# A change to a kernel

A Trainium2 kernel in Tile. Each change is traced through the code before it is run; then its result is given, and at the end why.

## The inputs

From the reference program:

~~~python
D_MODEL = 1024
BATCH = 1
SEQ = 256
DEPTH = 2
GRID_W = 64
CTX_LEN = 256
MIX_HALF = D_MODEL // 2
RET_HEADS = 4
RET_DV = MIX_HALF // RET_HEADS
RET_DK = RET_DV // 2
RET_DECAY_BASE = 5
GLA_HEADS = 4
GLA_DV = MIX_HALF // GLA_HEADS
GLA_DK = GLA_DV // 2
GLA_GATE_RANK = 16
GLA_GATE_TAU = 16.0
SCAN_CHUNK = 64
RET_QK = RET_HEADS * RET_DK
RET_V = RET_HEADS * RET_DV
GLA_QK = GLA_HEADS * GLA_DK
GLA_V = GLA_HEADS * GLA_DV
EVEN_SPLITS = (RET_QK, RET_QK, RET_V, RET_V, GLA_QK, GLA_QK, GLA_V, GLA_V, 2 * GLA_GATE_RANK)
EVEN_PROJ = 2 * RET_QK + 2 * RET_V + 2 * GLA_QK + 2 * GLA_V + 2 * GLA_GATE_RANK
ATT_HEAD_DIM = 64
ATT_Q_HEADS = D_MODEL // ATT_HEAD_DIM
ATT_GROUP = 4
ATT_KV_HEADS = ATT_Q_HEADS // ATT_GROUP
WINDOW = 128
ATT_BLOCK = 128
ATT_QW = ATT_Q_HEADS * ATT_HEAD_DIM
ATT_KVW = ATT_KV_HEADS * ATT_HEAD_DIM
ATT_PROJ = ATT_QW + 2 * ATT_KVW
ROPE_BASE = 10000.0
D_FF = 4 * D_MODEL
DEEPNORM_ALPHA = (2.0 * DEPTH) ** 0.25
LN_EPS = 1e-5
RMS_EPS = 1e-6
def setup_inputs(seed=0):
    out = dict(first_inputs(seed))
    for name, value in second_inputs(seed + 1).items():
        if name != "x":
            out[name + "_2"] = value
    return out
def setup_inputs(seed=0):
    import zlib
    import numpy as np
    out = dict(_drawn_inputs(seed))
    spreads = {}
    factors = {'ev_gla_gk_b': 8.0,
     'ev_gla_norm_g': 8.0,
     'od_sink': 8.0,
     'norm1_g_2': 4.004,
     'norm2_g_2': 7.382,
     'lb_logits_2': 7.178,
     'rec_out_g_2': 8.0,
     'q_norm_g_2': 8.0,
     'k_norm_g_2': 8.0,
     'idx_k_norm_g_2': 6.263,
     'idx_k_norm_b_2': 7.14,
     'attn_out_g_2': 8.0,
     'b_rg_2': 8.0,
     'b_re_2': 28.753}
    for name, (base, spread) in spreads.items():
        noise = np.random.default_rng([zlib.crc32(name.encode()), seed]).standard_normal(out[name].shape)
        drawn = base * np.exp(spread * noise) if base else spread * noise
        out[name] = __import__('jax').numpy.asarray(drawn.astype(out[name].dtype))
    for name, factor in factors.items():
        out[name] = (out[name] * factor).astype(out[name].dtype)
    return out
~~~

## The kernel

This version passes the check below. Parts that the changes do not touch are left out, as marked.

~~~python
import math
from contextlib import ExitStack
import numpy as np
import concourse.bass as bass
import concourse.tile as tile
from concourse import mybir
F32 = mybir.dt.float32
F32R = mybir.dt.float32r
BF = mybir.dt.bfloat16
I32 = mybir.dt.int32
AF = mybir.ActivationFunctionType
OP = mybir.AluOpType
AX = mybir.AxisListType
PS = bass.MemoryType.PSUM
# ... lines 15 to 21 stand in the diff
    f = np.float32
    c = {}
    c["ident"] = np.eye(128)
    le = (i[:, None] <= i[None, :]).astype(f)
    ge = (i[:, None] >= i[None, :]).astype(f)
    c["gla_f"] = np.concatenate([le - le[:, 63:64], le, 1 - le], 1) / 16
# ... lines 28 to 38 left out
    pos = np.where(d[:, None] < 32, (tok // 64)[None, :], (tok % 64)[None, :]).astype(f)
    ang = (pos * inv[d % 16][:, None]).astype(f)
# ... lines 41 to 43 left out
    pm = np.zeros((128, 128), f)
# ... lines 45 to 54 left out
    for h in (64, 32, 16, 8, 4, 2, 1):
        base = (i // (2 * h)) * 2 * h
        last = base + h - 1
        second = i > last
        a = i[:, None]
        m_ = np.where(second[None, :], (a > last[None, :]) & (a <= i[None, :]), (a > i[None, :]) & (a <= last[None, :]))
        lev.append(m_)
        msk.append((base[:, None] == base[None, :]) & ~second[:, None] & second[None, :])
    msk.append(np.eye(128))
# ... lines 64 to 66 left out
    adm = np.where(ch[None, :] <= ch[:, None], 0, NEG)
# ... lines 68 to 71 left out
    bk = np.where(r > 0, 16, 0) + np.where(n < 8, n, big)
    oh = np.zeros((128, 384), f)
    oh[bk, np.arange(384)] = 1
    c["buck"] = oh
    c["anti"] = np.eye(128)[::-1]
    c["lt"] = (i[:, None] < i[None, :]).astype(f)
    c["slot"] = np.broadcast_to(i[None, :], (128, 128))
    c["tie"] = np.broadcast_to(np.tile(4.0 - np.arange(4), 8)[None, :], (128, 32))
# ... lines 80 to 87 stand in the diff
    mc[5] = u
    mcb = np.broadcast_to(mc.reshape(1, 96 + 32)[:, :96], (128, 96))
    own = np.stack([(i[:, None] < np.array(PAIR_H)[None, :]), (i[:, None] >= np.array(PAIR_H)[None, :])], 2)
    c["moe"] = np.concatenate([mcb, own.reshape(128, 16).astype(f)], 1)
    return {k: np.ascontiguousarray(v, dtype=f) for k, v in c.items()}
CONSTS = shape_constants()
COFF = {}
_o = 0
for _k, _v in CONSTS.items():
    COFF[_k] = (_o, _v.shape[1])
    _o += _v.shape[1]
NCONST = _o
def const_array():
    return np.concatenate([CONSTS[k] for k in COFF], axis=1)
def emit(tc, I, out, taps=None, stop=None):
# ... lines 103 to 105 left out
    def nm(p):
        cnt[0] += 1
        return f"{p}{cnt[0]}"
    pe, ve, ac, po, sy = nc.tensor, nc.vector, nc.scalar, nc.gpsimd, nc.sync
    cp = st.enter_context(tc.tile_pool(name="const", bufs=1))
    wr = st.enter_context(tc.tile_pool(name="wraw", bufs=5))
    wh = st.enter_context(tc.tile_pool(name="whi", bufs=4))
    wl = st.enter_context(tc.tile_pool(name="wlo", bufs=4))
# ... lines 114 to 119 left out
    def pst(tag, shape=(128, 512)):
        return psum["pool"].tile(list(shape), F32, name=nm(tag + "_"), tag=tag, bufs=psum["tags"][tag])
    dp = st.enter_context(tc.tile_pool(name="dram", bufs=1, space=DR))
    ap_ = st.enter_context(tc.tile_pool(name="act", bufs=1))
    def tap(name, ap):
        if taps and name in taps:
            sy.dma_start(taps[name], ap)
# ... lines 127 to 137 left out
    def mt(tag, shape=(128, 512), dt=F32):
        pool, bufs, _ = misc[tag]
        return pool.tile(list(shape), dt, name=nm(tag + "_"), tag=tag, bufs=bufs)
    def t2(dt=F32, shape=(128, 512)):
        return mt("t2", shape, dt)
# ... lines 143 to 148 left out
    misc_tags(0, t2=8, ro=4, md=6, e2=3, t1=8)
    def t4(dt=F32, shape=(128, 1024)):
        return ap_.tile(list(shape), dt, name=nm("t4_"), tag="b4", bufs=NB["b4"])
    def sm(shape=(128, 16), dt=F32):
        return ap_.tile(list(shape), dt, name=nm("sm_"), tag="sm", bufs=NB["sm"])
    def mmps(shape=(128, 512)):
        return pst("g", shape)
    def xps(shape=(128, 512)):
        return pst("x", shape)
    psum_tags(g=4, x=4)
    CT = {}
    def cload(names, eng=None):
        for n in names:
            o, w = COFF[n]
            CT[n] = cp.tile([128, w], F32, name="c_" + n)
# ... lines 164 to 191 left out
    def rsqrt(o, i, eps, scale=None):
# ... lines 193 to 197 left out
    def act(o, i, fn, **k):
        return ac.activation(o, i, fn, **k)
    def split(src, hi, lo, heng=None, leng=None):
# ... lines 201 to 205 left out
    def wload(src):
        k, f = src.shape[1], src.shape[2]
        r = wr.tile([128, 2048], F32, name=nm("wr_"), tag="wr")
        v = r[:, :k * f].rearrange("p (k f) -> p k f", k=k)
        sy.dma_start(v, src)
        return v
    def wsplit(v, pairs=False, lengs=(None,), own=None):
        nk, f = v.shape[1], v.shape[2]
        per = min(nk, 1024 // f)
        o = []
        for p in range(0, nk, per):
            h = own() if own else wh.tile([128, 1024], F32R, name=nm("wh_"), tag="wh")
            l = own() if own else wl.tile([128, 1024], F32R, name=nm("wl_"), tag="wl")
            h, l = [x_[:, :per * f].rearrange("p (k f) -> p k f", k=per) for x_ in (h, l)]
            src = v[:, p:p + per]
            if pairs:
                for a in range(2):
                    split(src.rearrange("p k (a i d) -> p a k i d", a=2, i=4)[:, a],
                          h.rearrange("p k (i a d) -> p a k i d", a=2, i=4)[:, a],
                          l.rearrange("p k (i a d) -> p a k i d", a=2, i=4)[:, a])
            else:
                split(src, h, l, leng=lengs[p // per % len(lengs)])
            o += [(h[:, j], l[:, j]) for j in range(per)]
        return o
    def h4(dt=F32R):
        return ap_.tile([128, 1024], dt, name=nm("h4_"), tag="b4", bufs=NB["b4"])
    class Opnd:
        def __init__(self, ntok, nk=8):
# ... lines 234 to 243 left out
        def span(self, k, nk, c0, c1):
            g, j = divmod(k, self.per)
            return self._v(self.hi[g])[:, j:j + nk, c0:c1], self._v(self.lo[g])[:, j:j + nk, c0:c1]
        def __getitem__(self, k):
            return self.pair(k)
    def kview(w2d, k0, nk, c0, ncol):
        return w2d[k0 * 128:(k0 + nk) * 128, c0:c0 + ncol].rearrange("(k p) f -> p k f", p=128)
    HF = (slice(0, 512), slice(512, 1024))
    def c128(c):
        return slice(c * 128, (c + 1) * 128)
    def mm3(ps, ah, al, bh, bl, start, stop):
        pe.matmul(ps, ah, bh, start=start, stop=False)
        pe.matmul(ps, ah, bl, start=False, stop=False)
        pe.matmul(ps, al, bh, start=False, stop=stop)
    def gemm_f(w2d, c0, ncol, aT, ntok, evac, pairs=False, mid=None):
        nm_ = ncol // 128
        ps = [mmps((128, ntok)) for _ in range(nm_)]
        for half in range(2):
# ... lines 262 to 273 left out
    def mm_t(ps, aT, tsl, k, w, start, stop, cs=slice(None)):
# ... lines 275 to 279 left out
        ps = {t: mmps((128, ncol)) for t in toks}
        for half in range(2):
# ... lines 282 to 289 left out
    act(csil, crow, AF.Exp, scale=-1.0)
    ve.tensor_scalar(csil, csil, 1.0, None, op0=OP.add)
# ... lines 292 to 302 left out
    MOD = [(I["w_mod"][0], cT1, I["b_mod"][0], 2), (I["w_mod"][1], cT1, I["b_mod"][1], 2),
# ... lines 304 to 311 left out
    def mods_ev(i, blk, ps_of=xps):
        w2d, cT, _, _ = MOD[i]
        ev = biases.pop((i, blk), None) or bias_in(i, blk)
        ps = ps_of((128, 128))
        for half in range(2):
# ... lines 317 to 331 left out
    def mods_steps(blocks):
        def one_k(S, k):
            i, blk, n = S["of"]
            w2d, cT, _, _ = MOD[i]
# ... lines 336 to 345 left out
        def sum_up(S):
            i, blk, n = S["of"]
            ps = xps((128, 128))
            for a in range(4):
                for r in range(n):
                    pe.matmul(ps[32 * a:32 * a + 32, :], oneh[:, r], S["s"][r][:, c128(a)], start=r == 0, stop=r == n - 1,
                              skip_group_check=True, tile_position=(0, 32 * a))
# ... lines 353 to 355 left out
        def turn(S):
            i, blk, n = S["of"]
            if blk not in (4, 5, 10, 11):
                mods_col(i, blk, S["ev"])
        P = Q = None
        for i, blk in blocks:
            S = {"of": (i, blk, 2 if i == 0 or (i == 1 and blk < 4) else 1)}
# ... lines 363 to 391 left out
        hi, lo = dst.span(k, nk, c0, c0 + n)
        split(hv, hi, lo, heng=ve)
    def transpose_in(srcs, dst, c0, sc, bi, ks=range(0, 8, 2)):
# ... lines 395 to 406 left out
    W = I["ev_w_in"][0]
# ... lines 408 to 413 left out
        w2d, cT, b, _ = MOD[0]
        ev, ps = md(), xps((128, 128))
# ... lines 416 to 418 left out
        for half in range(2):
            w = wr.tile([128, 4, 512], F32, name=nm("wr_"), tag="wr")
# ... lines 421 to 468 left out
    act(u, ex, AF.Identity, scale=-1.0, bias=one)
    act(lg, u, AF.Ln)
    ve.tensor_scalar(mk, u, 1.0, None, op0=OP.is_equal)
# ... lines 472 to 511 left out
        sq = t2()
        po.tensor_tensor(sq, o, o, op=OP.mult)
        ss = sm((128, 4))
# ... lines 515 to 527 left out
        ps = xps()
        for a in range(4):
            pe.transpose(ps[:, c128(a)], y[:, c128(a)], ident)
        hi, lo = yT[kchunk]
# ... lines 532 to 553 left out
    ps = xps()
# ... lines 555 to 579 left out
    gemm_f(W, 1536, 512, hT, 512, ev_f(qb, kb, 0.125, 1.0), mid=low_gates)
# ... lines 581 to 651 left out
    for h_, (o, ss) in enumerate(heads):
# ... lines 653 to 660 left out
    dec, att = {}, {}
    def ret_decay(head):
        lf, lb = lg[:, head:head + 1], lg[:, 4 + head:5 + head]
        D = t4()
# ... lines 665 to 689 left out
        att[head] = Ax, Ac
# ... lines 691 to 699 left out
    for h_, (o, ss) in enumerate(heads):
# ... lines 701 to 707 left out
    ps = xps((128, 64))
# ... lines 709 to 711 left out
    def sc_bias(i, j, cs, cb, name, nrow=2):
        s_ = cp.tile([128, nrow, 8], F32, name=name + "s")
        b_ = cp.tile([128, nrow, 8], F32, name=name + "b")
# ... lines 715 to 721 left out
    def brow1024(src_ap, eng=None):
        t_ = t4()
        (eng or po).dma_start(t_, bass.AP(tensor=src_ap.tensor, offset=src_ap.offset, ap=[[0, 128], [1, 1024]]))
# ... lines 725 to 735 left out
        po.tensor_tensor(z, z, rows[0], op=OP.mult)
        po.tensor_tensor(z, z, rows[1], op=OP.add)
# ... lines 738 to 747 left out
        for _ in range(n):
# ... lines 749 to 768 left out
    ps = {t: mmps() for t in (2, 3, 0, 1)}
    for half in (1, 0):
# ... lines 771 to 778 left out
    for half in (1, 0):
        for k, x_ in enumerate(wsplit(wload(kview(Wo, half * 4, 4, 512, 512)))):
# ... lines 781 to 799 left out
        hi, lo = hid[j]
        split(s, hi, lo)
    W1, W2 = I["mlp_w1"][0], I["mlp_w2"][0]
# ... lines 803 to 811 left out
        ps = mmps()
# ... lines 813 to 817 left out
    ps = [mmps() for _ in range(4)]
# ... lines 819 to 903 left out
    po.dma_start(sinkr, bass.AP(tensor=I["od_sink"].tensor, offset=I["od_sink"].offset, ap=[[0, 128], [1, 16]]))
    nsink = cp.tile([128, 16], F32, name="nsink")
    for cb in range(2):
        ve.tensor_scalar(nsink[:, cb * 8:cb * 8 + 8].rearrange("p (m h) -> p m h", h=2),
                         sinkr[:, cb * 8:cb * 8 + 8].rearrange("p (h m) -> p m h", h=2), -1.0, None, op0=OP.mult)
    W = I["od_w_qkv"][0]
    def rope(raw, dst):
        ps = xps((128, 256))
        pe.matmul(ps, CT["perm"], raw, start=True, stop=True)
        tmp = t1()
# ... lines 914 to 943 left out
    for cb in range(2):
        def ev_q(m, ps, cb=cb):
# ... lines 946 to 955 left out
    T_ = [dict() for _ in pairs]
    def a_scores(i):
        cb, tq, m = pairs[i]
        s_ = T_[i]["s"] = pst("s", (128, 2, 512))
        qs = slice(m * 256 + tq * 128, m * 256 + tq * 128 + 128)
        ks = slice(cb * 512, cb * 512 + 512)
# ... lines 962 to 969 left out
        cb, tq, m = pairs[i]
# ... lines 971 to 976 left out
        s_, nmx = T_[i]["s"], T_[i]["nmx"]
        e, den = t4(), sm((128, 4))
# ... lines 979 to 996 left out
        cb, tq, m = pairs[i]
# ... lines 998 to 1036 left out
    W = I["od_w_out"][0]
    def od_out(cb, half):
        r = wr.tile([128, 2048], F32, name=nm("wr_"), tag="wr")
# ... lines 1040 to 1049 left out
    for cb in range(2):
# ... lines 1051 to 1064 left out
    W1, W2 = I["mlp_w1"][1], I["mlp_w2"][1]
# ... lines 1066 to 1086 left out
            sB2 = cp.tile([128, 8], F32, name="sB2")
# ... lines 1088 to 1129 left out
        for hf in range(2):
# ... lines 1131 to 1134 left out
        ss = sm((128, 1))
# ... lines 1136 to 1139 left out
    def x2_chain(a):
        zz, w_ = x2[a], t4()
        tmp = [e2(), e2()] if a == 0 else [xsq[:, hf] for hf in HF]
        bs, mv = sm((128, 2, 6)), sm((128, 2))
        for hf in range(2):
# ... lines 1145 to 1150 left out
        ss = rms_rows(zz, w_ if a else xsq)
# ... lines 1152 to 1160 left out
    W = I["w_in_2"][0]
# ... lines 1162 to 1185 left out
    def ev_qk(dst, cc):
        def f(t, ps):
            sq = t2()
            act(sq, ps, AF.Square)
            ss = sm((128, 8))
# ... lines 1191 to 1194 left out
            def turn():
                p2 = xps((128, 4, 128))
                for m in range(4):
                    pe.transpose(p2[:, m], sq[:, m * 128:(m + 1) * 128], ident)
                act(dst.rearrange("p (m n) -> p m n", m=4)[:, :, t * 128:(t + 1) * 128], p2, AF.Copy,
                    scale=colp[:, cc:cc + 1])
            later.append(turn)
        return f
    PROJ = [("t", 512, ev_rf), ("f", 0, ev_rq), ("t", 1536, ev_rg), ("t", 1024, ev_to(vv)),
            ("f", 3584, ev_iq), ("t", 2048, ev_qk(aqT, 0)), ("t", 2560, ev_qk(akT, 1)), ("t", 3072, ev_to(av))]
    pw, pp = {}, {}
    def p_split(n):
        if n < 2 * len(PROJ):
            g, half = divmod(n, 2)
            kind, c0, _ = PROJ[g]
            src = kview(W, half * 4, 4, c0, 512) if kind == "t" else kview(W, 0, 8, c0 + half * 256, 256)
            pw[n] = wsplit(wload(src), lengs=(po, po) if n == 1 else (ve, po))
    def p_step(n):
        p_split(n + 1)
        g, half = divmod(n, 2)
        kind, c0, evac = PROJ[g]
# ... lines 1216 to 1240 left out
    misc_tags(0, t2=10, t1=5)
# ... lines 1242 to 1246 left out
    o_, w_ = COFF["hl"]
# ... lines 1248 to 1262 left out
    ps = xps((72, 256))
# ... lines 1264 to 1270 left out
    for t in range(2):
        ps = xps((128, 72))
# ... lines 1273 to 1283 left out
        def turn(t=t, n_=n_):
            ps2 = xps((128, 128))
            pe.transpose(ps2, n_, ident)
            act(ikT[:, t * 128:(t + 1) * 128], ps2, AF.Identity, scale=colp[:, 2:3], bias=colp[:, 3:4])
# ... lines 1288 to 1290 left out
        ps = xps((128, 4, 128))
# ... lines 1292 to 1297 left out
    for t in range(2):
        act(ft[t], ft[t], AF.Ln)
        hi, lo = t2(F32R), t2(F32R)
# ... lines 1301 to 1311 left out
    ps = xps((8, 384))
# ... lines 1313 to 1319 left out
    U = [dict() for _ in range(8)]
    def h_decay(u):
        h, t = divmod(u, 2)
        D = U[u]
        pc = pst("c", (128, 2, 512))
        for hf, rhs in ((0, hlA[:, 0:512]), (1, hlB if t else hlA[:, 512:1024])):
# ... lines 1326 to 1335 left out
    def h_scores(u):
        h, t = divmod(u, 2)
        D = U[u]
        ps = pst("s", (128, 8, 128))
# ... lines 1340 to 1351 left out
    def h_out(u):
        h, t = divmod(u, 2)
        D = U[u]
# ... lines 1355 to 1363 left out
    def scores(tq):
        nk = 128 * (tq + 1)
        sc, work = t1()[:, :nk], t1()[:, :nk]
        scw[tq] = sc, work
        per = 512 // nk
        groups = [[2 * (j + i) + o for j in range(per)] for i in range(0, 4, per) for o in range(2)]
        for gi, grp in enumerate(groups):
# ... lines 1371 to 1377 left out
            for j, hh in enumerate(grp):
                first = admt[:, 0:128] if tq == 0 else admt[:, 128:384]
# ... lines 1380 to 1382 left out
    def top8(tq, rnd):
        sc, work = scw[tq]
        src = work if rnd else sc
# ... lines 1386 to 1393 left out
    for u in range(10):
# ... lines 1395 to 1413 left out
        if u == 5:
            biases.update({b_: bias_in(*b_) for b_ in fills})
        if u == 6:
            Bt = [t4(), t4()]
            for h in range(8):
                b_ = btab[h, :]
                po.dma_start(Bt[h // 4][:, (h % 4) * 256:(h % 4) * 256 + 256],
                             bass.AP(tensor=b_.tensor, offset=b_.offset, ap=[[1, 128], [1, 256]]))
    for a in rounds:
        top8(*a)
# ... lines 1424 to 1448 stand in the diff
    def up_in(wn, srcs):
        got = [[], []]
        for half in range(2):
# ... lines 1452 to 1474 stand in the diff
        act(sq, O[t], AF.Square)
        ss = sm((128, 4))
        ve.tensor_reduce(ss, sq.rearrange("p (a b) -> p a b", a=4), axis=AX.X, op=OP.add)
        rsqrt(ss, ss, 1e-6, 1.0 / 128)
        for h in range(4):
            ve.scalar_tensor_tensor(sq[:, c128(h)], O[t][:, c128(h)], ss[:, h:h + 1],
                                    rgs[:, t * 512 + h * 128:t * 512 + h * 128 + 128], op0=OP.mult, op1=OP.mult)
        out_T(sq, 0, t)
    pairs = [(tq, m) for tq in (1, 0) for m in range(4)]
    T_ = [dict() for _ in pairs]
    den = {tq: sm((128, 8)) for tq in range(2)}
    oo = {}
    def d_scores(i):
        tq, m = pairs[i]
        nk = 128 * (tq + 1)
        T_[i]["s"] = []
        for hd in range(2):
            s_ = pst("s", (128, nk))
            T_[i]["s"].append(s_)
            pr = slice(64 * hd, 64 * hd + 64)
            hh = 2 * m + hd
            pe.matmul(s_, aqT[pr, m * 256 + tq * 128:m * 256 + tq * 128 + 128], akT[pr, m * 256:m * 256 + nk],
                      start=True, stop=False, skip_group_check=True)
# ... lines 1498 to 1500 left out
    def d_max(i):
        nmx = T_[i]["nmx"] = sm((128, 2))
        for hd in range(2):
            ve.tensor_reduce(nmx[:, hd:hd + 1], T_[i]["s"][hd], axis=AX.X, op=OP.max, negate=True)
    def d_exp(i):
        tq, m = pairs[i]
        s_, nmx = T_[i]["s"], T_[i]["nmx"]
        e = T_[i]["e"] = t2(F32, (128, 2, 128 * (tq + 1)))
        for hd in range(2):
            act(e[:, hd], s_[hd], AF.Exp, bias=nmx[:, hd:hd + 1], accum_out=den[tq][:, 2 * m + hd:2 * m + hd + 1])
    def d_turn(i):
        tq, m = pairs[i]
        pt = T_[i]["pt"] = pst("t", (128, 2, tq + 1, 128))
# ... lines 1514 to 1516 left out
    def d_evac(i):
        tq, m = pairs[i]
        pT = T_[i]["pT"] = t2(F32, (128, 2, tq + 1, 128))
        act(pT.rearrange("p a b c -> p (a b c)"), T_[i]["pt"].rearrange("p a b c -> p (a b c)"), AF.Copy)
    def d_av(i):
        tq, m = pairs[i]
        if m == 0:
            oo[tq] = pst("o", (128, 8, 64))
        for hd in range(2):
            hh = 2 * m + hd
# ... lines 1527 to 1559 stand in the diff
    ac.dma_start(brt[:, 0:4], bass.AP(tensor=I["b_rg_2"].tensor, offset=I["b_rg_2"].offset, ap=[[0, 128], [1, 4]]))
# ... lines 1561 to 1566 stand in the diff
            pe.matmul(ps, bB2[:, k:k + 1].to_broadcast([128, 128]), wg[:, k], start=k == 0, stop=k == 7)
        ve.tensor_add(brt, brt, ps)
    d_scores(0)
    d_max(0)
    for i in range(9):
# ... lines 1572 to 1580 left out
            d_av(i - 1)
        if i < 8:
            d_turn(i)
        if i in (0, 1):
            rec_out(1 - i)
        if i == 6:
            router_in()
# ... lines 1588 to 1600 stand in the diff
            early["w3_2"] = up_in("w3_2", pair0)
            early["w2_2"] = down_in(pair0)
    x3 = x2
    def x3_add(t, cb):
# ... lines 1605 to 1611 stand in the diff
            pe.transpose(ps[:, j], x3[t][:, c128(4 * cb + j)], ident)
        xT = t2(F32, (128, 4, 128))
        act(xT, ps, AF.Copy)
        if cb == 0:
            lps[t] = pst("t" if t else "o", (128, 20))
        for j in range(4):
            pe.matmul(lps[t], xT[:, j], wgs[:, 4 * cb + j], start=cb + j == 0, stop=cb + j == 4)
    def rms_in(t):
        ss = cp.tile([128, 4], F32, name=f"rr{t}")
        sq = t4()
        for hf in range(2):
            act(sq[:, HF[hf]], x3[t][:, HF[hf]], AF.Square, accum_out=ss[:, hf:hf + 1])
        ve.tensor_tensor(ss[:, 2:3], ss[:, 0:1], ss[:, 1:2], op=OP.add)
        rr[t] = ss[:, 2:3]
        return rsqrt(ss[:, 2:3], ss[:, 2:3], 1e-6, 1.0 / 1024)
    def parts_in(t):
        hi, lo = xhl[t] = h4(), h4()
        a = act(hi, x3[t], AF.Copy, scale=rr[t])
        ve.scalar_tensor_tensor(lo, x3[t], rr[t], hi.bitcast(F32), op0=OP.mult, op1=OP.subtract)
        return a
    def late(after, fn):
        with ExitStack() as es:
            for i_ in after:
                es.enter_context(tc.issue_after(i_.ins))
# ... lines 1636 to 1657 stand in the diff
        return
    R_ = t2()
    off = 0
    def shaped(v, shape):
        if len(shape) == 2:
            return v.rearrange("p (a b) -> p a b", a=shape[0])
        if len(shape) == 3:
            return v.rearrange("p (a b c) -> p a b c", a=shape[0], b=shape[1])
        return v
    def rv(*shape):
        nonlocal off
        n = int(np.prod(shape))
        v = R_[:, off:off + n]
        off += n
        return shaped(v, shape)
    tie = CT["tie"][:, 0:8].rearrange("p (a b) -> p a b", a=2)
    places, keys, room, sign, base, number = [CT["moe"][:, 16 * j:16 * j + 16] for j in range(6)]
    own = CT["moe"][:, 96:112].rearrange("p (a b) -> p a b", a=8)
    lgt = rv(2, 20)
    for t in (1, 0):
        ve.scalar_tensor_tensor(lgt[:, t], lps[t], rr[t], brt, op0=OP.mult, op1=OP.add)
    gm, g_oh, tm2 = rv(2, 1), rv(2, 4), rv(2, 1)
    def first_max(src, oh, mx):
        ve.tensor_reduce(mx, src, axis=AX.X, op=OP.max)
        ve.tensor_tensor(oh, src, mx.to_broadcast([128, 2, 4]), op=OP.is_equal)
        ve.tensor_tensor(oh, oh, tie, op=OP.mult)
        ve.tensor_reduce(tm2, oh, axis=AX.X, op=OP.max)
        return ve.tensor_tensor(oh, oh, tm2.to_broadcast([128, 2, 4]), op=OP.is_equal)
    gl = lgt[:, :, 0:4]
    first_max(gl, g_oh, gm)
    em = rv(2, 4, 4)
    ein = rv(2, 4)
    ve.tensor_tensor(em, lgt[:, :, 4:20].rearrange("p t (g e) -> p t e g", g=4),
                     g_oh[:, :, None, :].to_broadcast([128, 2, 4, 4]), op=OP.mult)
    ve.tensor_reduce(ein, em, axis=AX.X, op=OP.add)
    oh1, oh2, m1, m2, en2 = rv(2, 4), rv(2, 4), rv(2, 1), rv(2, 1), rv(2, 4)
# ... lines 1694 to 1700 stand in the diff
    late((aft1,), lambda: parts_in(0))
# ... lines 1702 to 1712 stand in the diff
    ve.scalar_tensor_tensor(key, ps[:, 2], 32.0, keys, op0=OP.mult, op1=OP.add)
# ... lines 1714 to 1751 stand in the diff
    ve.tensor_tensor(big[:, 0], pm, number[:, None, :].to_broadcast([128, 16, 16]), op=OP.mult)
    ve.tensor_reduce(eid, big[:, 0], axis=AX.X, op=OP.add)
    ei = cp.tile([128, 16], I32, name="ei")
    ve.tensor_copy(ei, eid)
    def placed(dst, src):
        ve.tensor_tensor(big, pm[:, None].to_broadcast([128, 2, 16, 16]), src[:, :, None, :].to_broadcast([128, 2, 16, 16]), op=OP.mult)
# ... lines 1758 to 1766 stand in the diff
    act(eg, eg, AF.Exp)
    ve.tensor_reduce(gate, eg, axis=AX.X, op=OP.add)
    ew, w1_, w2_, comb = rv(2, 1), rv(2, 1), rv(2, 1), rv(2, 4)
    ve.tensor_tensor(ew, m2, m1, op=OP.subtract)
    act(ew, ew, AF.Exp)
    ve.scalar_tensor_tensor(w1_, ew, 1.0, gate, op0=OP.add, op1=OP.mult)
    ve.reciprocal(w1_, w1_)
    ve.tensor_tensor(w2_, w1_, ew, op=OP.mult)
    ve.tensor_tensor(comb, oh1, w1_.to_broadcast([128, 2, 4]), op=OP.mult)
    ve.tensor_tensor(oh2, oh2, w2_.to_broadcast([128, 2, 4]), op=OP.mult)
    ve.tensor_tensor(comb, comb, oh2, op=OP.add)
    cw, cws = rv(2, 16), rv(2, 16)
# ... lines 1779 to 1785 stand in the diff
    g2 = brow1024(mods_dram[2][0, 5120:6144])
# ... lines 1787 to 1794 stand in the diff
        if PAIR_H[p] == 64:
            return [(0, 64, 0), (64, 64, 1)]
        return [(c, 32, int(c >= PAIR_H[p])) for c in range(0, 128, 32)]
    def put(t, cs):
        sy.dma_start(out[0, t * 128:(t + 1) * 128, cs], acc[t][:, cs])
    def up(p, w):
# ... lines 1801 to 1807 stand in the diff
        ps = xps((128, 4, 128))
        for m in range(4):
            pe.transpose(ps[:, m], he[:, m * 128:(m + 1) * 128], ident)
        hT_ = t2()
        act(hT_, ps.rearrange("p a b -> p (a b)"), AF.Copy)
        return hT_
    def scatter_in(p):
        ps = xps((128, 2, 128))
        for t in range(2):
            pe.transpose(ps[:, t], Gr[t][:, c128(p)].bitcast(F32), ident)
# ... lines 1818 to 1840 stand in the diff
                    pe.matmul(ps, gt[:, c128(t)], y[2 * hf + part], start=part == 0, stop=part == 1)
                ve.tensor_add(acc[t][:, HF[hf]], ps, acc[t][:, HF[hf]])
                if end:
# ... lines 1844 to 1858 stand in the diff
        ve.tensor_reduce(ov2[:, 0:1], over, axis=AX.XY, op=OP.max)
        ps = xps((128, 2))
        pe.matmul(ps[:, 0:1], ones, ov2[:, 0:1], start=True, stop=True)
        ve.tensor_scalar(ov2[:, 1:2], ps[:, 0:1], 1.0, None, op0=OP.min)
        ve.tensor_copy(ovi, ov2[:, 1:2])
    def gated(p, pa, pb):
        sg, he = t2(), t2()
        act(sg, pa, AF.Silu)
        ve.scalar_tensor_tensor(he, pb, cbs[:, p:p + 1], sg, op0=OP.mult, op1=OP.mult)
        return he
    W1, W2, W3 = {0: early["w1_2"]}, {0: early["w2_2"]}, {0: early["w3_2"]}
    Y, S_ = {}, {}
    def fetch(*what):
        for wn, p in what:
            if p > 7:
                continue
# ... lines 1875 to 1913 stand in the diff
        xT = [t4(), t4()]
        for t in range(2):
            xr = t4()
            sy.dma_start(xr, x3_dram[t * 128:(t + 1) * 128, :])
            act(xr, xr, AF.Copy, scale=rr[t])
            for k in range(8):
                ps = xps((128, 128))
                pe.transpose(ps, xr[:, c128(k)], ident)
                act(xT[t][:, c128(k)], ps, AF.Identity, scale=sB2[:, k:k + 1], bias=bB2[:, k:k + 1])
        for u in range(16):
            src = expert_at(u)
            w = {}
            for t in range(2):
                h = []
                for wn in ("w1_2", "w3_2"):
                    ps = mmps()
                    for half in range(2):
                        v = wload(kview(src(wn), half * 4, 4, 0, 512))
                        for k in range(4):
                            pe.matmul(ps, xT[t][:, c128(half * 4 + k)], v[:, k], start=half + k == 0, stop=half + k == 4)
                    h.append(ps)
                sg, he = t2(), t2()
                act(sg, h[0], AF.Silu)
                ve.scalar_tensor_tensor(he, h[1], cov[:, t, u:u + 1], sg, op0=OP.mult, op1=OP.mult)
                hT_ = turn(he)
                yp = [xps(), xps()]
                for half in range(2):
                    v = wload(kview(src("w2_2"), half * 2, 2, 0, 1024))
                    for m in range(2):
                        for hf in range(2):
                            pe.matmul(yp[hf], hT_[:, c128(half * 2 + m)], v[:, m, HF[hf]], start=half + m == 0, stop=half + m == 2,
                                      skip_group_check=True)
# ... lines 1946 to 1953 left out
def kernel(**inputs):
# ... lines 1955 to 1957 left out
    arrays, I = {}, {}
    data = dict(inputs)
    data["consts"] = const_array()
    for name, a in data.items():
        a = np.ascontiguousarray(a)
        arrays[name + "_in"] = a
        I[name] = nc.dram_tensor(name + "_in", a.shape, mybir.dt.from_np(a.dtype), kind="ExternalInput").ap()
# ... lines 1965 to 1969 left out
~~~

## The check

Each version is built for the chip and then run in the instruction-level simulator with its race detector on. The run must end, and the outputs must be finite and agree with the reference within bounds. A version can fail by a data race, a semaphore race, a deadlock, NaN or inf, wrong values, a read of memory that it has not written, or a refusal by the build. The simulator fills memory that was never written with NaN and refuses most reads of bytes that still belong to an earlier tile. Tile gives a tile its slot at its first write; tiles of one tag take their slots in the order in which the code first writes them, while other ready work may be reordered; a deadlock over slots is found when the kernel is built.

## Change 1, to the kernel above

~~~diff
--- before.py
+++ after.py
@@ -15,7 +15,7 @@
 DR = bass.MemoryType.DRAM
 ALPHA = 4.0 ** 0.25
 NEG = -1.0e30
-PAIR_H = (64, 96, 96, 96, 64, 64, 64, 64)
+PAIR_H = (64, 64, 96, 96, 96, 64, 64, 64)
 BUCKET_FROM = (12, 16, 23, 32, 46, 64, 91)
 def shape_constants():
     i = np.arange(128)
@@ -80,8 +80,8 @@
     u = np.arange(16)
     first = u < 8
     mc = np.zeros((8, 16), f)
-    mc[0] = np.where(first, np.where(u == 0, 0, u + 1), np.where(u == 8, 1, 24 - u))
-    mc[1] = np.where(u == 0, 3.0e6, np.where(u == 1, 2.0e6, 15 - u))
+    mc[0] = np.where(first, np.where(u < 2, 2 * u, u + 2), np.where(u < 10, 2 * u - 15, 25 - u))
+    mc[1] = np.where(u < 4, 1.0e6 * (5 - u), 15 - u)
     mc[2] = np.array([PAIR_H[p] for p in range(8)] + [128 - PAIR_H[p] for p in range(8)])
     mc[3] = np.where(first, 1, -1)
     mc[4] = np.where(first, -1, 128)
@@ -1424,25 +1424,21 @@
     psum_tags(s=2, t=1, o=1, g=4)
     misc_tags(1, wx=2, md=3)
     homes = {"n": 0}
+    HOMES, HOMES_ON = "bbxxrrrrrbbhhhh", "xxrrrrrbbbhhhh"
     def w_in_rows(src):
         n = homes["n"]
         homes["n"] += 1
         k = src.shape[1] // 2
-        if n < 2:
+        home = HOMES[n] if n < 15 else HOMES_ON[(n - 15) % 14]
+        if home in "xr":
+            r = mt("wx", (128, 2048)) if home == "x" else wr.tile([128, 2048], F32, name=nm("wr_"), tag="wr")
+            sy.dma_start(r.rearrange("p (k f) -> p k f", k=2 * k), src)
+            r = r.rearrange("p (k f) -> p k f", k=2 * k)
+            return [r[:, j] for j in range(2 * k)]
+        if home == "b":
             ts = [t4() for _ in range(2)]
         else:
-            n = (n - 2) % 11
-            if n < 2:
-                r = mt("wx", (128, 2048))
-            elif n < 7:
-                r = wr.tile([128, 2048], F32, name=nm("wr_"), tag="wr")
-            else:
-                r = None
-                ts = [wh.tile([128, 1024], F32, name=nm("wh_"), tag="wh"), wl.tile([128, 1024], F32, name=nm("wl_"), tag="wl")]
-            if r is not None:
-                sy.dma_start(r.rearrange("p (k f) -> p k f", k=2 * k), src)
-                r = r.rearrange("p (k f) -> p k f", k=2 * k)
-                return [r[:, j] for j in range(2 * k)]
+            ts = [wh.tile([128, 1024], F32, name=nm("wh_"), tag="wh"), wl.tile([128, 1024], F32, name=nm("wl_"), tag="wl")]
         for j, t_ in enumerate(ts):
             sy.dma_start(t_.rearrange("p (k f) -> p k f", k=k), src[:, j * k:(j + 1) * k])
         return [t_.rearrange("p (k f) -> p k f", k=k)[:, j] for t_ in ts for j in range(k)]
@@ -1452,23 +1448,28 @@
             for a in range(2):
                 got[a] += w_in_rows(kview(srcs[a](wn), half * 4, 4, 0, 512))
         return got
-    def down_in(srcs):
-        got = [[], []]
+    def down_in(srcs, end=False):
+        got = [[[], []], [[], []]]
         for half in range(2):
             for a in range(2):
-                got[a] += w_in_rows(kview(srcs[a]("w2_2"), half * 2, 2, 0, 1024))
+                if end:
+                    got[a][half] = w_in_rows(kview(srcs[a]("w2_2"), 0, 4, half * 512, 512))
+                    continue
+                for r in w_in_rows(kview(srcs[a]("w2_2"), half * 2, 2, 0, 1024)):
+                    for hf in range(2):
+                        got[a][hf].append(r[:, HF[hf]])
         return got
-    pair0 = [lambda wn, e=e: I[wn][0, e] for e in range(2)]
+    pair0, pair1 = [[lambda wn, e=e: I[wn][0, e] for e in (p, p + 1)] for p in (0, 2)]
     early = {}
     mixT = Opnd(256)
-    def out_T(y, k0, t):
-        ps = pst("t", (128, 4, 128))
-        for m in range(4):
+    def out_T(y, k0, t, nk=4):
+        ps = pst("t", (128, nk, 128))
+        for m in range(nk):
             pe.transpose(ps[:, m], y[:, m * 128:(m + 1) * 128], ident)
-        hi, lo = mixT.span(k0, 4, t * 128, t * 128 + 128)
-        for m in range(4):
-            act(hi[:, m], ps[:, m], AF.Copy, scale=ocol[:, k0 + m:k0 + m + 1])
-            ve.scalar_tensor_tensor(lo[:, m], ps[:, m], ocol[:, k0 + m:k0 + m + 1], hi[:, m].bitcast(F32),
+        for m in range(nk):
+            hi, lo = mixT.span(k0 + m, 1, t * 128, t * 128 + 128)
+            act(hi[:, 0], ps[:, m], AF.Copy, scale=ocol[:, k0 + m:k0 + m + 1])
+            ve.scalar_tensor_tensor(lo[:, 0], ps[:, m], ocol[:, k0 + m:k0 + m + 1], hi[:, 0].bitcast(F32),
                                     op0=OP.mult, op1=OP.subtract)
     def rec_out(t):
         sq = t2()
@@ -1527,33 +1528,32 @@
             for c in range(tq + 1):
                 pe.matmul(oo[tq][:, hh], T_[i]["pT"][:, hd, c], av[:, c * 512 + hh * 64:c * 512 + hh * 64 + 64],
                           start=c == 0, stop=c == tq, skip_group_check=True)
-    def att_out(tq):
-        o = oo[tq]
-        rd = sm((128, 8))
-        ve.reciprocal(rd, den[tq])
-        at = t2(F32, (128, 8, 64))
-        ve.tensor_tensor(at, o, rd[:, :, None].to_broadcast([128, 8, 64]), op=OP.mult)
-        tap(f"att{tq}", at.rearrange("p h d -> p (h d)"))
-        sq = t2(F32, (128, 8, 64))
+    def att_out(tq, h0=0, n=8):
+        rd = sm((128, n))
+        ve.reciprocal(rd, den[tq][:, h0:h0 + n])
+        at = t2(F32, (128, n, 64))
+        ve.tensor_tensor(at, oo[tq][:, h0:h0 + n], rd[:, :, None].to_broadcast([128, n, 64]), op=OP.mult)
+        sq = t2(F32, (128, n, 64))
         ve.tensor_tensor(sq, at, at, op=OP.mult)
-        ss = sm((128, 8))
+        ss = sm((128, n))
         ve.tensor_reduce(ss, sq, axis=AX.X, op=OP.add)
         rsqrt(ss, ss, 1e-6, 1.0 / 64)
-        ve.tensor_tensor(at, at, ss[:, :, None].to_broadcast([128, 8, 64]), op=OP.mult)
+        ve.tensor_tensor(at, at, ss[:, :, None].to_broadcast([128, n, 64]), op=OP.mult)
         return at.rearrange("p h d -> p (h d)")
     W = I["w_out_2"][0]
     g1 = brow1024(mods_dram[2][0, 2048:3072])
     ow, ops = {}, {}
     def ow_split(half, cb):
         ow[half, cb] = wsplit(wload(kview(W, half * 4, 4, cb * 512, 512)), lengs=(ve, po))
-    def o_mm(half, t, cb):
+    def o_mm(half, t, cb, ks=range(4)):
         if half == 0:
             ops[t, cb] = mmps()
-        for k in range(4):
+        for k in ks:
             mm_t(ops[t, cb], mixT, c128(t), half * 4 + k, ow[half, cb][k], half == 0 and k == 0, half == 1 and k == 3)
     rt = t4()
     wg, wgs = [rt[:, o:o + 160].rearrange("p (k n) -> p k n", k=8) for o in (400, 560)]
     ones, brt = rt[:, 720:848], rt[:, 848:868]
+    ltb, onesb = [rt[:, o:o + 64].bitcast(BF) for o in (884, 948)]
     cload_into(rt, ["lt", "slot", "tie", "moe"])
     ac.dma_start(wg[:, :, 0:4], I["w_rg_2"][0].rearrange("(k p) f -> p k f", p=128))
     ac.dma_start(wg[:, :, 4:20], I["w_re_2"][0].rearrange("(k p) f -> p k f", p=128))
@@ -1561,6 +1561,8 @@
     ac.dma_start(brt[:, 4:20], bass.AP(tensor=I["b_re_2"].tensor, offset=I["b_re_2"].offset, ap=[[0, 128], [1, 16]]))
     def router_in():
         po.memset(ones, 1.0)
+        po.memset(onesb, 1.0)
+        act(ltb, CT["lt"], AF.Copy)
         ve.tensor_tensor(wgs, wg, sB2[:, :, None].to_broadcast([128, 8, 20]), op=OP.mult)
         ps = pst("s", (128, 20))
         for k in range(8):
@@ -1588,13 +1590,16 @@
         if i in (1, 2):
             ow_split(0, i - 1)
         if i in (4, 5, 6, 7):
-            o_mm(0, 1 - (i - 4) // 2, i % 2)
+            o_mm(0, 1 - i % 2, (i - 4) // 2)
         if i == 5:
             at1 = att_out(1)
+        if i == 7:
+            out_T(at1, 4, 1)
+            at0 = att_out(0, 0, 4)
+        if i in (6, 8):
+            ow_split(1, i // 2 - 3)
         if i == 8:
-            out_T(at1, 4, 1)
-        if i in (6, 7):
-            ow_split(1, i - 6)
+            out_T(at0, 4, 0, 2)
         if i == 2:
             early["w1_2"] = up_in("w1_2", pair0)
         if i == 7:
@@ -1605,7 +1610,7 @@
         cs = HF[cb]
         tmp = t2()
         ve.tensor_mul(tmp, ops[t, cb], g1[:, cs])
-        ve.tensor_add(x3[t][:, cs], x3[t][:, cs], tmp)
+        return ve.tensor_add(x3[t][:, cs], x3[t][:, cs], tmp)
     def logits_half(t, cb):
         ps = pst("s", (128, 4, 128))
         for j in range(4):
@@ -1636,22 +1641,22 @@
             fn()
     x3_dram = dp.tile([256, 1024], F32, name="x3_dram")
     xhl, lps, rr = [None, None], [None, None], [None, None]
-    at0 = att_out(0)
+    at0 = att_out(0, 4, 4)
     for cb in range(2):
         o_mm(1, 1, cb)
         x3_add(1, cb)
-    out_T(at0, 4, 0)
+        o_mm(1, 0, cb, range(2))
+    out_T(at0, 6, 0, 2)
     logits_half(1, 0)
     rms_in(1)
-    o_mm(1, 0, 0)
-    x3_add(0, 0)
+    for cb in range(2):
+        o_mm(1, 0, cb, range(2, 4))
+        aft0 = x3_add(0, cb)
     logits_half(1, 1)
-    o_mm(1, 0, 1)
-    logits_half(0, 0)
-    x3_add(0, 1)
-    logits_half(0, 1)
-    aft0 = rms_in(0)
-    parts_in(1)
+    for cb in range(2):
+        logits_half(0, cb)
+    rms_in(0)
+    late((aft0,), lambda: parts_in(1))
     tap("x3", x3[0])
     if stop == "mix":
         st.close()
@@ -1694,7 +1699,8 @@
     first_max(ein, oh1, m1)
     ve.scalar_tensor_tensor(en2, oh1, -3.0e38, ein, op0=OP.mult, op1=OP.add)
     first_max(en2, oh2, m2)
-    s4, sel = rv(2, 4), rv(2, 4, 4)
+    s4 = rv(2, 4)
+    sel = rt[:, 868:884].bitcast(BF).rearrange("p (t g e) -> p t g e", t=2, g=4)
     ve.tensor_tensor(s4, oh1, oh2, op=OP.add)
     aft1 = ve.tensor_tensor(sel, g_oh[:, :, :, None].to_broadcast([128, 2, 4, 4]),
                             s4[:, :, None, :].to_broadcast([128, 2, 4, 4]), op=OP.mult)
@@ -1702,11 +1708,11 @@
     sel = sel.rearrange("p t g e -> p t (g e)")
     psum_tags(g=4, x=4)
     ps = xps((128, 3, 16))
-    pe.matmul(ps[:, 0:2].rearrange("p a b -> p (a b)"), CT["lt"], sel.rearrange("p a b -> p (a b)"), start=True, stop=False,
+    pe.matmul(ps[:, 0:2].rearrange("p a b -> p (a b)"), ltb, sel.rearrange("p a b -> p (a b)"), start=True, stop=False,
               skip_group_check=True)
-    pe.matmul(ps[:, 1], ones, sel[:, 0], start=False, stop=False, skip_group_check=True)
+    pe.matmul(ps[:, 1], onesb, sel[:, 0], start=False, stop=False, skip_group_check=True)
     for t in range(2):
-        pe.matmul(ps[:, 2], ones, sel[:, t], start=False, stop=t == 1, skip_group_check=True)
+        pe.matmul(ps[:, 2], onesb, sel[:, t], start=False, stop=t == 1, skip_group_check=True)
     rk1 = rv(2, 16)
     ve.scalar_tensor_tensor(rk1, ps[:, 0:2], 1.0, sel, op0=OP.add, op1=OP.mult)
     key = rv(16)
@@ -1714,38 +1720,59 @@
     Gr = [h4() for _ in range(2)]
     pos = rv(2, 16)
     over, cov = rv(2, 16), cp.tile([128, 2, 16], F32, name="cov")
-    def slots_of(dst, v, cols, eng):
-        n = v.shape[2]
-        o_, r_, s_, b_ = [x_[:, None, cols].to_broadcast([128, 2, n]) for x_ in (over[:, 0], room, sign, base)]
-        o_ = over[:, :, cols]
-        eng.tensor_tensor(o_, v, r_, op=OP.is_gt)
-        eng.tensor_tensor(dst, v, s_, op=OP.mult)
-        eng.tensor_tensor(dst, dst, b_, op=OP.add)
-        eng.scalar_tensor_tensor(dst, o_, 1000.0, dst, op0=OP.mult, op1=OP.add)
-    def one_hot(p):
+    def slots_of(dst, v, by):
+        sh = [128, 2] + list(v.shape[2:])
+        r_, s_, b_ = [by(x_[:, None])[:, 0][:, None].to_broadcast(sh) for x_ in (room, sign, base)]
+        o_ = by(over)
+        ve.tensor_tensor(o_, v, r_, op=OP.is_gt)
+        ve.tensor_tensor(dst, v, s_, op=OP.mult)
+        ve.tensor_tensor(dst, dst, b_, op=OP.add)
         for t in (1, 0):
+            ve.scalar_tensor_tensor(dst[:, t], o_[:, t], 1000.0, dst[:, t], op0=OP.mult, op1=OP.add)
+    def one_hot(p, ts=(1, 0)):
+        for t in ts:
             d = Gr[t][:, c128(p)]
             ve.tensor_scalar(d, CT["slot"], pos[:, t, p:p + 1], None, op0=OP.is_equal)
             a = ve.scalar_tensor_tensor(d, CT["slot"], pos[:, t, 8 + p:9 + p], d.bitcast(F32), op0=OP.is_equal, op1=OP.add)
         return a
-    slots_of(pos[:, :, 0:9:8], rk1[:, :, 0:2], slice(0, 9, 8), ve)
-    aft0 = one_hot(0)
-    xg = [t4() for _ in range(8)]
-    def gather(k, p0, p1):
+    def by_pair(x):
+        return x.rearrange("p t (h q) -> p t q h", h=2)[:, :, 0:2]
+    slots_of(by_pair(pos), rk1[:, :, 0:4].rearrange("p t (q h) -> p t q h", q=2), by_pair)
+    for t in (1, 0):
+        for p in range(2):
+            aft0 = one_hot(p, (t,))
+    xg = {}
+    xt = {p0: [t4() for _ in range(n)] for p0, n in ((0, 2), (6, 2), (2, 4))}
+    def gather(p0, p1, apart=False):
         n = (p1 - p0) * 128
-        ps = xps((128, n))
-        for t in (1, 0):
+        per = 1024 // n
+        ts = xt[p0]
+        g_ = [ts[k // per][:, k % per * n:k % per * n + n] for k in range(8)]
+        for p in range(p0, p1):
+            xg[p] = [x_[:, c128(p - p0)] for x_ in g_]
+        b = 512 // n
+        ps = [None] * (8 // b)
+        def mm(k, t):
+            if ps[k // b] is None:
+                ps[k // b] = xps((128, b, n))
             for part in range(2):
-                pe.matmul(ps, xhl[t][part][:, c128(k)], Gr[t][:, p0 * 128:p1 * 128], start=part == 0 and t == 1,
-                          stop=part == 1 and t == 0)
-        act(xg[k][:, p0 * 128:p1 * 128], ps, AF.Identity, scale=sB2[:, k:k + 1], bias=bB2[:, k:k + 1])
+                pe.matmul(ps[k // b][:, k % b], xhl[t][part][:, c128(k)], Gr[t][:, p0 * 128:p1 * 128],
+                          start=part == 0 and t == 1, stop=part == 1 and t == 0, skip_group_check=True)
+        if apart:
+            for k in range(8):
+                mm(k, 1)
+        for k in range(8):
+            if not apart:
+                mm(k, 1)
+            mm(k, 0)
+            act(g_[k], ps[k // b][:, k % b], AF.Identity, scale=sB2[:, k:k + 1], bias=bB2[:, k:k + 1])
     order = st.enter_context(ExitStack())
     order.enter_context(tc.manual_schedule(engines={mybir.EngineType.PE, mybir.EngineType.SP}))
-    for k in range(8):
-        gather(k, 0, 1)
+    gather(0, 2, True)
     rnk, eid = rv(16), cp.tile([128, 16], F32, name="eid")
     pm = t2()[:, 0:256].rearrange("p (a b) -> p a b", a=16)
-    ve.tensor_tensor(pm, key[:, None, :].to_broadcast([128, 16, 16]), key[:, :, None].to_broadcast([128, 16, 16]), op=OP.is_gt)
+    with tc.issue_after(aft0.ins):
+        ve.tensor_tensor(pm, key[:, None, :].to_broadcast([128, 16, 16]), key[:, :, None].to_broadcast([128, 16, 16]), op=OP.is_gt)
     ve.tensor_reduce(rnk, pm, axis=AX.X, op=OP.add)
     ve.tensor_tensor(pm, rnk[:, None, :].to_broadcast([128, 16, 16]), places[:, :, None].to_broadcast([128, 16, 16]), op=OP.is_equal)
     big = t2().rearrange("p (t a b) -> p t a b", t=2, a=16)
@@ -1758,9 +1785,9 @@
         return ve.tensor_reduce(dst, big, axis=AX.X, op=OP.add)
     rks = rv(2, 16)
     placed(rks, rk1)
-    for c0 in (1, 9):
-        slots_of(pos[:, :, c0:c0 + 7], rks[:, :, c0:c0 + 7], slice(c0, c0 + 7), ve)
-    for p in range(1, 4):
+    for c0 in (2, 10):
+        slots_of(pos[:, :, c0:c0 + 6], rks[:, :, c0:c0 + 6], lambda x: x[:, :, c0:c0 + 6])
+    for p in (6, 7):
         one_hot(p)
     eg, gate = rv(2, 4), rv(2, 1)
     ve.tensor_tensor(eg, gl, gm.to_broadcast([128, 2, 4]), op=OP.subtract)
@@ -1779,7 +1806,7 @@
     ve.tensor_tensor(cw.rearrange("p t (g e) -> p t g e", g=4), g_oh[:, :, :, None].to_broadcast([128, 2, 4, 4]),
                      comb[:, :, None, :].to_broadcast([128, 2, 4, 4]), op=OP.mult)
     placed(cws, cw)
-    for p in range(4, 8):
+    for p in range(2, 6):
         one_hot(p)
     for t in range(2):
         po.dma_start(x3_dram[t * 128:(t + 1) * 128, :], x3[t])
@@ -1787,8 +1814,8 @@
     acc = x3
     SP = mybir.EngineType.SP
     def expert_at(u):
-        if u in (0, 8):
-            return pair0[u // 8]
+        if u % 8 < 2:
+            return (pair0, pair1)[u % 8][u // 8]
         v = nc.values_load(ei[0:1, u:u + 1], engines=(SP,), min_val=0, max_val=15)
         return lambda wn: I[wn][0][bass.ds(v, 1)].rearrange("a d f -> (a d) f")
     def columns(p):
@@ -1801,7 +1828,7 @@
         ps = mmps()
         for k in range(8):
             for c, n, a in columns(p):
-                pe.matmul(ps[c:c + n, :], xg[k][:, p * 128 + c:p * 128 + c + n], w[a][k], start=k == 0, stop=k == 7,
+                pe.matmul(ps[c:c + n, :], xg[p][k][:, c:c + n], w[a][k], start=k == 0, stop=k == 7,
                           skip_group_check=True, tile_position=(0, c))
         return ps
     def turn(he):
@@ -1818,23 +1845,22 @@
         g_ = t1(F32R)
         act(g_, ps.rearrange("p a b -> p (a b)"), AF.Copy)
         return g_
-    def down(hT_, p, w, end):
+    def down(hT_, p, w, gt=None):
         yp = [xps(), xps()]
-        order = [(m, hf) for m in range(4) for hf in range(2)]
-        if end:
-            order[4:] = [(m, hf) for hf in range(2) for m in (2, 3)]
         y = [t2(F32R) for _ in range(4)]
-        for m, hf in order:
+        for m, hf in [(m, hf) for m in range(4) for hf in range(2)] if gt is None else [(m, hf) for hf in range(2) for m in range(4)]:
             for c, n, a in columns(p):
-                pe.matmul(yp[hf][c:c + n, :], hT_[:, m * 128 + c:m * 128 + c + n], w[a][m][:, HF[hf]], start=m == 0, stop=m == 3,
+                pe.matmul(yp[hf][c:c + n, :], hT_[:, m * 128 + c:m * 128 + c + n], w[a][hf][m], start=m == 0, stop=m == 3,
                           skip_group_check=True, tile_position=(0, c))
             if m == 3:
                 yf = t2()
                 ve.tensor_mul(yf, yp[hf], g2[:, HF[hf]])
                 split(yf, y[2 * hf], y[2 * hf + 1])
+                if gt is not None:
+                    scatter(gt, y, [hf], True)
         return y
-    def scatter(gt, y, end):
-        for hf in range(2):
+    def scatter(gt, y, hfs=range(2), end=False):
+        for hf in hfs:
             for t in range(2):
                 ps = mmps()
                 for part in range(2):
@@ -1844,15 +1870,14 @@
                     put(t, HF[hf])
     cbs = cp.tile([128, 8], F32, name="cbs")
     ovi = cp.tile([128, 1], I32, name="ovi")
-    def slot_weights():
-        ps = xps((128, 8, 2))
-        for p in range(8):
-            for t in range(2):
-                pe.matmul(ps[:, p], Gr[t][:, c128(p)].bitcast(F32), cws[:, t, p:p + 9:8], start=t == 0, stop=t == 1,
-                          skip_group_check=True)
-        cb2 = rv(8, 2)
-        ve.tensor_tensor(cb2, ps, own, op=OP.mult)
-        ve.tensor_reduce(cbs, cb2, axis=AX.X, op=OP.add)
+    cb2s = rv(8, 2)
+    def slot_weights(p):
+        ps = xps((128, 2))
+        for t in range(2):
+            pe.matmul(ps, Gr[t][:, c128(p)].bitcast(F32), cws[:, t, p:p + 9:8], start=t == 0, stop=t == 1)
+        cb2 = cb2s[:, p]
+        ve.tensor_tensor(cb2, ps, own[:, p], op=OP.mult)
+        ve.tensor_reduce(cbs[:, p:p + 1], cb2, axis=AX.X, op=OP.add)
     def left_over():
         ve.tensor_tensor(cov, over, cws, op=OP.mult)
         ov2 = rv(2)
@@ -1875,39 +1900,41 @@
             if p not in S_:
                 S_[p] = [expert_at(p), expert_at(8 + p)]
             D = {"w1_2": W1, "w2_2": W2, "w3_2": W3}[wn]
-            D[p] = down_in(S_[p]) if wn == "w2_2" else up_in(wn, S_[p])
+            D[p] = down_in(S_[p], p == 7) if wn == "w2_2" else up_in(wn, S_[p])
     S_[0] = pair0
     fetch(("w1_2", 1))
     pa = up(0, W1.pop(0))
-    for k in range(8):
-        gather(k, 1, 4)
-    slot_weights()
     fetch(("w3_2", 1))
+    slot_weights(0)
     pb = up(0, W3.pop(0))
     he = gated(0, pa, pb)
-    for k in range(8):
-        gather(k, 4, 8)
-    left_over()
-    fetch(("w1_2", 2), ("w2_2", 1))
+    fetch(("w1_2", 2))
+    gather(6, 8)
     tr = turn(he), scatter_in(0)
-    Y[0] = down(tr[0], 0, W2.pop(0), False)
+    Y[0] = down(tr[0], 0, W2.pop(0))
+    fetch(("w2_2", 1))
     pa = up(1, W1.pop(1))
-    scatter(tr[1], Y.pop(0), False)
+    scatter(tr[1], Y.pop(0))
+    gather(2, 6)
+    slot_weights(1)
     fetch(("w3_2", 2))
     pb = up(1, W3.pop(1))
     he = gated(1, pa, pb)
+    left_over()
     for p in range(2, 8):
         fetch(("w1_2", p + 1))
         pa = up(p, W1.pop(p))
-        fetch(("w2_2", p))
+        slot_weights(p)
+        fetch(*[("w2_2", p), ("w3_2", p + 1)][::1 if p < 6 else -1])
+        if p == 7:
+            pb = up(p, W3.pop(p))
         tr = turn(he), scatter_in(p - 1)
-        Y[p - 1] = down(tr[0], p - 1, W2.pop(p - 1), False)
-        fetch(("w3_2", p + 1))
-        pb = up(p, W3.pop(p))
+        Y[p - 1] = down(tr[0], p - 1, W2.pop(p - 1))
+        if p < 7:
+            pb = up(p, W3.pop(p))
         he = gated(p, pa, pb)
-        scatter(tr[1], Y.pop(p - 1), False)
-    tr = turn(he), scatter_in(7)
-    scatter(tr[1], down(tr[0], 7, W2.pop(7), True), True)
+        scatter(tr[1], Y.pop(p - 1))
+    down(turn(he), 7, W2.pop(7), scatter_in(7))
     order.close()
     ovn = nc.values_load(ovi[0:1, 0:1], min_val=0, max_val=1)
     with tc.If(ovn > 0):
~~~

### Trace

**Step 1, the hunks.**
- `PAIR_H`, `mc[0]`, `mc[1]`: slot splits, places and forced keys; experts 0 to 3 are now fixed to pairs 0 and 1.
- `HOMES`, `HOMES_ON`: expert weights now go to tag `b4` (two `t4()` per call) after n = 1 too, besides `wx`, `wr` and `wh`/`wl`.
- `down_in`: result indexed `[a][hf][m]`; `end` loads by column half.
- `out_T` takes `nk`; `att_out` takes a head range.
- `ltb`, `onesb`: bf16 views in `rt`; `router_in` fills them; `sel` becomes bf16 in `rt`.
- Loop over `i`: `o_mm`, `ow_split`, `out_T` move; the tail splits token tile 0's second half by chunks.
- `slots_of`, `one_hot`, `by_pair`: two pairs are placed before the sort.
- `gather`: pairs (0,2), (6,8), (2,6), with tiles `xt` of tag `b4`, PSUM tag `x`.
- `expert_at`, `up`, `down`, `scatter`, `slot_weights`: new indexing; `slot_weights` per pair.
- Final sequence: fetches, gathers and downs reordered under the manual order of PE and SP.

**Step 2, places and keys.** For u = 0..7 `mc[0]` gives 0, 2, 4, 5, 6, 7, 8, 9. For u = 8..15 it gives 1, 3, 15, 14, 13, 12, 11, 10. That is a permutation of 0..15. Keys 5e6, 4e6, 3e6, 2e6 force experts 0..3 to ranks 0..3, and 32 times a count cannot cross a gap of 1e6; all values stay below 2^24. Rank 1 goes to u = 8, rank 2 to u = 1, rank 3 to u = 9. `(pair0, pair1)[u % 8][u // 8]` gives experts 0, 1, 2, 3 for u = 0, 8, 1, 9, which agrees.

**Step 3, `slots_of`.** `by_pair(pos)` is [128, 2, 2, 2] over (t, q, h) with u = 8h + q. The source has expert 2q + h, which matches step 2. `by(x_[:, None])[:, 0][:, None]` is [128, 1, 2, 2], broadcast to the same shape. The later calls cover columns 2..7 and 10..15, so `over` is written in all 16. An unselected row gives -1 or 128, and neither matches a slot.

**Step 4, the bf16 views.** `sel` takes words 868..883 (32 bf16), `ltb` 884..947, `onesb` 948..1011, within 1024; `brt` ends at 868, and the four constants fill 128 + 128 + 32 + 112 = 400. `router_in` at i = 6 writes `onesb` and `ltb` before the rank matmuls. The values are 0 and 1, exact in bf16, with fp32 sums in PSUM.

**Step 5, head ranges and `mixT`.** At i = 7 `d_av(6)` has run, so heads 0..5 of tile 0 exist; `att_out(0, 0, 4)` reads heads 0..3. Chunks 4, 5 come from `out_T(at0, 4, 0, 2)` at i = 8, and chunks 6, 7 from `out_T(at0, 6, 0, 2)`. `o_mm(1, 0, cb, range(2))` reads 4, 5 and the later `range(2, 4)` reads 6, 7. The stop flag falls at k = 3, last.

**Step 6, do `wh` slots close a cycle?** Each `ow_split` takes two `wh` tiles of four. `ow[1,0]` at i = 6 follows the `o_mm(0, *, 0)` of i = 4, 5. Call n = 11 (`h`) at i = 7 takes one tile, then `ow[1,1]` takes two. Its second tile needs the first of `ow[1,0]` (k = 0, 1), which is free after `o_mm(1, 0, 0, range(2))`. That stands before `o_mm(1, 1, 1)` in the code and needs only chunks 4, 5. No cycle there.

**Step 7, count the weight homes.** Each `up_in` or `down_in` makes four calls.
- w1 of pair 0, n = 0..3: b b x x.
- w3 of pair 0, n = 4..7: r r r r.
- w2 of pair 0, n = 8..11: r b b h.
- w1 of pair 1, n = 12..15: h h h, then `HOMES_ON[0]` = x.
- w3 of pair 1, n = 16..19: x r r r.
- w1 of pair 2, n = 20..23: `HOMES_ON[5..8]` = r r b b.
- w2 of pair 1, n = 24..27: b h h h.

**Step 8, the five `wr` slots.** `wr` has `bufs=5`. Calls 4..8 fill it. Calls 17, 18, 19, 20 take the four slots freed by `up(0, W3.pop(0))`. Call 21 needs the fifth, which holds n = 8: rows 0, 1 of w2 of expert 0, read only in `Y[0] = down(tr[0], 0, W2.pop(0))`. So the DMA of n = 21 waits for `down` of pair 0 on PE.

**Step 9, what stands behind n = 21?** `tc.manual_schedule(engines={... PE, ... SP})` keeps SP in code order, so the DMAs of n = 22, 23, which first write four `t4()` tiles of tag `b4`, come after n = 21, hence after `down(0)`. The code is:
`fetch(("w1_2", 2))`, `gather(6, 8)`, `tr = turn(he), scatter_in(0)`, `Y[0] = down(...)`.
Does anything before `down(0)` first write a `b4` tile? Yes: `act(g_[k], ps[k // b][:, k % b], ...)` in `gather(6, 8)` first writes `xt[6]`, two `t4()` tiles. Their `tile()` calls are early, but the slot is given at the first write, and that write stands after n = 22, 23 in the code. The tag's order puts it behind those DMAs.

**Step 10, can PE pass the blocked evacuation?** For (6, 8), n = 256 and b = 2, so `ps` holds four `xps` tiles, all four `x` slots after `psum_tags(g=4, x=4)`. `turn(he)` asks for a fifth `xps`, which must wait until ACT has evacuated the gather's first one. That evacuation waits on n = 22, n = 22 waits on n = 21 on SP, n = 21 waits on `down(0)`, and `down(0)` needs `hT_` from `turn`. The cycle closes whatever the size of `NB["b4"]`.

**Step 11, could another order save it?** PE and SP are fixed by the manual schedule, and the first-write order of `b4` is fixed by the code. ACT reordering does not help, because the blocked write is itself held by the tag. The old fetches used no `b4` home after n = 1, so they had no such link.

**Step 12, the rest in brief.** `down` reads `w[a][hf][m]`: for `end` the four rows of a column half, otherwise `r[:, HF[hf]]`, both 512 wide. `gather(0, 2, True)` also uses exactly four `x` tiles, each evacuated with no fetch between. In one bank the start flag of k = 1 clears bits of k = 0's part, and with `apart` the t = 0 matmuls for k = 0 would follow that clear. The Trainium skill's PSUM page says `first_mm` clears the written bits of the whole 2 KiB bank on the written quadrants. With `b = 2`, `mm(0, 1)` then `mm(1, 1)` start in the same bank, and `mm(0, 0)` then finds clear bits in its columns and overwrites the t = 1 sum. That would be a second fault, wrong values, but only in a run.

**Step 13, weighing.** Two faults stand. The slot cycle of steps 8 to 10 is found when the kernel is built; the overwritten partial sum of step 12 would show only in the simulated run. The forecast is a deadlock at build, with wrong values next in line if the build gets through.

Verdict before the run: it deadlocks (chance of passing: 4 in 100).

### Result

The version deadlocked.

~~~text
DeadlockException: Deadlock detected!
Tile wr_1989_11116 (needed by I-11117, InstDMACopy from kernel.py::210) is waiting for a slot of tag 'wr' of pool 'wraw' (bufs=5); all of that tag's slots are held by wr_1977_11090, wr_1978_11092, wr_1979_11094, wr_1980_11096, wr_1981_11098.
If the tiles on a line above must be live at the same time, raise bufs= for their tag or give some of them another tag.
  line 1993, in kernel: with tile.TileContext(nc) as tc:
~~~

## Why change 1 failed

Another version passed the same check. Against the failing version:

~~~diff
--- before.py
+++ after.py
@@ -1424,7 +1424,7 @@
     psum_tags(s=2, t=1, o=1, g=4)
     misc_tags(1, wx=2, md=3)
     homes = {"n": 0}
-    HOMES, HOMES_ON = "bbxxrrrrrbbhhhh", "xxrrrrrbbbhhhh"
+    HOMES, HOMES_ON = "bbxxrrrrrbbhhhh", "xxrrrrrbhhhhbb"
     def w_in_rows(src):
         n = homes["n"]
         homes["n"] += 1
@@ -1544,7 +1544,10 @@
     g1 = brow1024(mods_dram[2][0, 2048:3072])
     ow, ops = {}, {}
     def ow_split(half, cb):
-        ow[half, cb] = wsplit(wload(kview(W, half * 4, 4, cb * 512, 512)), lengs=(ve, po))
+        ow[half, cb] = wsplit(ow_raw.pop((half, cb)), lengs=(ve, po))
+    ow_raw = {}
+    def ow_load(half, cb):
+        ow_raw[half, cb] = wload(kview(W, half * 4, 4, cb * 512, 512))
     def o_mm(half, t, cb, ks=range(4)):
         if half == 0:
             ops[t, cb] = mmps()
@@ -1588,7 +1591,9 @@
         if i == 6:
             router_in()
         if i in (1, 2):
+            ow_load(0, i - 1)
             ow_split(0, i - 1)
+            ow_load(1, i - 1)
         if i in (4, 5, 6, 7):
             o_mm(0, 1 - i % 2, (i - 4) // 2)
         if i == 5:
@@ -1757,7 +1762,7 @@
                 ps[k // b] = xps((128, b, n))
             for part in range(2):
                 pe.matmul(ps[k // b][:, k % b], xhl[t][part][:, c128(k)], Gr[t][:, p0 * 128:p1 * 128],
-                          start=part == 0 and t == 1, stop=part == 1 and t == 0, skip_group_check=True)
+                          start=part == 0 and t == 1 and k % b == 0, stop=part == 1 and t == 0, skip_group_check=True)
         if apart:
             for k in range(8):
                 mm(k, 1)
@@ -1908,14 +1913,14 @@
     slot_weights(0)
     pb = up(0, W3.pop(0))
     he = gated(0, pa, pb)
+    gather(6, 8)
     fetch(("w1_2", 2))
-    gather(6, 8)
     tr = turn(he), scatter_in(0)
     Y[0] = down(tr[0], 0, W2.pop(0))
-    fetch(("w2_2", 1))
     pa = up(1, W1.pop(1))
     scatter(tr[1], Y.pop(0))
     gather(2, 6)
+    fetch(("w2_2", 1))
     slot_weights(1)
     fetch(("w3_2", 2))
     pb = up(1, W3.pop(1))
~~~

The message names a `wr` tile needed by an `InstDMACopy` at `kernel.py::210`; counted from the printed lines, that is `sy.dma_start(v, src)` in `wload`.

The five holders have consecutive names. They are weight calls n = 4 to 8, issued at i = 7: four `r` homes for `early["w3_2"]` and one for `early["w2_2"]`. Names 1982 to 1987 then fit `b`, `b`, `h`. Name 1988 fits the `pT` of `d_evac(7)`, so 1989 is the `wload` inside `ow_split(1, 1)`.

The change moved that split from i = 7, ahead of the early loads, to i = 8 by `if i in (6, 8):`. With `bufs=5`, all `wr` slots hold expert weights until `up(0, W3.pop(0))` or `down` of pair 0. Those need `x3`, which needs `o_mm(1, t, 1)`, which reads `ow[1, 1]`. The cycle is closed.

The rule comes from the stated check and the message: a tile waits until its tag has a free slot.

In the passing kernel `if i in (6, 7):` stood before the i = 7 loads, so the raw tile came first.

`ow_load(1, i - 1)` at i = 1, 2 restores that order, and cures it.

On a chip. The build stops while the instructions are being ordered, so no program exists and nothing reaches a chip.

The trace in hindsight. Right outcome, wrong cause. Step 6 came nearest: it saw `ow[1,1]` follow call n = 11, but checked only `wh`, not the raw `wr` tile that `wload` takes. Step 8 drops the same tile: the next `wr` tile in code order after calls 4 to 8 is the raw tile of `ow_split(1, 1)`, not that of call 17, so "Calls 17, 18, 19, 20 take the four slots" is false. Step 13 is false in its count: "Two faults stand" should be at least three. Its forecast of a deadlock at build held, but the cycle that the build reported is `ow_split(1, 1)` blocked by calls 4 to 8, not that of steps 8 to 10.

Apart from that dropped tile, the cycle of steps 8 to 10 recounts correctly, but the build did not report it; the passing version issues `gather(6, 8)` before `fetch(("w1_2", 2))`, so it lacks it. The overwrite of step 12 was not run either; the skill's PSUM page supports it, and the passing version's `k % b == 0` removes it. The result settles neither.

To carry over. When a load is moved later past prefetches that share its tag, count the tag's slots at its new place, raw staging tiles included, and ask whether any holder is released only after work that needs the moved load.
